# A change to a kernel

A Trainium2 kernel in Tile. Each change is traced through the code before it is run; then its result is given, and at the end why.

## The inputs

From the reference program:

~~~python
D_MODEL = 1024
BATCH = 1
SEQ = 256
DEPTH = 1
A_HEADS = 8
A_HEAD_DIM = 128
IDX_HEADS = 8
IDX_DIM = 64
TOPK_MAX = 256
Q_BLOCK = 128
REL_BUCKETS = 32
REL_MAX_DIST = 128
B_HEADS = 8
B_HEAD_DIM = D_MODEL // B_HEADS
B_CHUNK = 64
C_HEADS = 4
C_QK_DIM = 256
C_V_DIM = 512
C_CHUNK = 128
N_GROUPS = 4
EXPERTS_PER_GROUP = 8
N_EXPERTS = N_GROUPS * EXPERTS_PER_GROUP
EXPERT_TOPK = 2
D_EXPERT = 512
EPS = 1e-6
A_WIDTH = A_HEADS * A_HEAD_DIM
B_WIDTH = B_HEADS * B_HEAD_DIM
C_QK_WIDTH = C_HEADS * C_QK_DIM
C_V_WIDTH = C_HEADS * C_V_DIM
IN_SPLITS = (A_WIDTH, A_WIDTH, A_WIDTH, IDX_HEADS * IDX_DIM, IDX_DIM, IDX_HEADS,
             B_WIDTH, B_WIDTH, B_WIDTH, B_WIDTH,
             C_QK_WIDTH, C_QK_WIDTH, C_V_WIDTH, C_V_WIDTH,
             D_MODEL, D_MODEL, D_MODEL)
N_IN = sum(IN_SPLITS)
DEPTH_2 = 2
N_A = DEPTH_2 // 2
N_B = DEPTH_2 - N_A
D_FF = ((8 * D_MODEL // 3 + 127) // 128) * 128
FFN_RES_SCALE = 0.5
D_A = 2 * D_MODEL
CHUNK = 128
SGU_GROUPS = 8
def setup_inputs(seed=0):
    out = dict(first_inputs(seed))
    for name, value in second_inputs(seed + 1).items():
        if name != "x":
            out[name + "_2"] = value
    return out
def setup_inputs(seed=0):
    import zlib
    import numpy as np
    out = dict(_drawn_inputs(seed))
    spreads = {}
    factors = {'norm2_g': 2.765,
     'hgrn_norm_g': 4.145,
     'router_group_b': 64.0,
     'router_expert_b': 8.0,
     'ffn_norm_2': 3.866,
     'mix_norm_2': 3.916,
     'a_ln_g_2': 33.074,
     'a_ln_b_2': 32.238,
     'a_b_s_2': 4.81,
     'kv_norm_2': 20.349,
     'final_norm_2': 8.328}
    for name, (base, spread) in spreads.items():
        noise = np.random.default_rng([zlib.crc32(name.encode()), seed]).standard_normal(out[name].shape)
        drawn = base * np.exp(spread * noise) if base else spread * noise
        out[name] = jnp.asarray(drawn.astype(out[name].dtype))
    for name, factor in factors.items():
        out[name] = (out[name] * factor).astype(out[name].dtype)
    return out
~~~

## The kernel

This version passes the check below. Parts that the changes do not touch are left out, as marked.

~~~python
import numpy as np
from contextlib import ExitStack, contextmanager
import concourse.bass as bass
import concourse.tile as tile
from concourse import mybir
from concourse.bass import ds
F32 = mybir.dt.float32
F32R = mybir.dt.float32r
I32 = mybir.dt.int32
U8 = mybir.dt.uint8
AF = mybir.ActivationFunctionType
OP = mybir.AluOpType
AX = mybir.AxisListType
PSUM = bass.MemoryType.PSUM
DRAM = bass.MemoryType.DRAM
D = 1024
S = 256
KT = D // 128
NEG = -1.0e38
REPL = -3.4e38
EPS = 1e-6
NE = 32
DE = 512
CAP = 64
DFF = 2816
NF = DFF // 128
AH = 8
BH = 8
CH = 4
# ... lines 30 to 36 stand in the diff
PADS = 320, 128, 128, 224
BESIDE = 8
TCK = dict(schedule_with_timeline_sim=True)
def pack_b(w):
    k, n = w.shape
    return w.reshape(k // 128, 128, n // 256, 256).transpose(2, 1, 0, 3).reshape(n // 256, 128, -1)
def pack_a(w):
    k, n = w.shape
    return w.reshape(k // 512, 4, 128, n // 512, 512).transpose(3, 0, 2, 1, 4).reshape(-1, 128, 2048)
def pack_o(w):
    k = w.shape[0]
    return w.reshape(k // 256, 2, 128, 1024).transpose(0, 2, 1, 3).reshape(k // 256, 128, 2048)
def col(v):
    return v.reshape(-1, 128).T
def constants():
    p = np.arange(128)
    out = {}
    ident = np.eye(128, dtype=np.float32)
    out["ident"] = ident
    out["anti"] = np.ascontiguousarray(ident[::-1])
# ... lines 57 to 98 left out
def pack(inp):
# ... lines 100 to 139 left out
    a["w_e"] = np.concatenate([eg, eu, ed], 1)
# ... lines 141 to 157 left out
class Program:
# ... lines 159 to 184 left out
    def stage(self, ap, n=2048):
        if self.ahead:
            return self.ahead.pop(0)
        ws = self.stg.tile([128, 2048], F32, name="ws", bufs=WS)
        self.nc.sync.dma_start(ws[:, :n], ap)
        return ws
    def whl(self, dt, last, o=0):
        t = self.stg.tile([128, 2112], dt, name="whd", bufs=1) if last else self.stg.tile([128, 2112], dt, name="whl", bufs=WHL - 1)
        return t[:, o:o + 2048]
# ... lines 194 to 199 left out
    def load_split(self, ap, kt, n=2048, o=0):
        nc = self.nc
        ws = self.stage(ap, n)
# ... lines 203 to 208 left out
        for i in range(2):
# ... lines 210 to 212 left out
            else:
                whl = self.whl(F32R, j == WHL - 1, o)
                wh, wl = whl[:, :1024], whl[:, 1024:]
            src = ws[:, i * m:i * m + m]
# ... lines 217 to 219 left out
            for ins, other in zip((w1, w2), behind or ()):
                if other is not None:
                    self.no_sync(ins, other)
# ... lines 223 to 239 left out
    def unit_b(self, ap, hi, lo, kt=KT, n=2, mid=None):
        w = self.weights(ap, kt)
        ps = self.psum.tile([128, n, S], F32, name="mm", tag="mm", bufs=4)
        for j in range(n):
            for k in range(kt):
                ins = self.mm3(ps[:, j], *w(k, j * 128, j * 128 + 128), hi[:, k], lo[:, k], k == 0, k == kt - 1)
                if j and k == 0 and mid is not None:
                    self.no_sync(ins, after)
# ... lines 248 to 250 left out
    def mms(self, n=1, tag="mm"):
        ps = [self.psum.tile([128, 512], F32, name=tag, tag=tag, bufs=4) for _ in range(n)]
        return ps if n > 1 else ps[0]
    def block_a(self, aps, hi, lo, mid=None, between=None):
        ps = self.mms(2)
# ... lines 256 to 269 left out
    def acc4(self):
        return [[self.psum.tile([128, 512], F32, name="bg", tag="bg", bufs=4) for _ in range(2)] for _ in range(2)]
    def unit_o(self, acc, ap, pairs, first, last, mid=None):
# ... lines 273 to 277 left out
        def mms(k, t, h):
            ts = slice(t * 128, t * 128 + 128)
            return self.mm3(acc[t][h], pairs[k][0][:, ts], pairs[k][1][:, ts], *w(k, h * 512, h * 512 + 512), first and k == 0, last and k == 1)
# ... lines 281 to 300 left out
    def rms(self, junk, name="rs"):
# ... lines 302 to 304 left out
        for t in range(2):
            ins = nc.scalar.activation(junk, self.x[:, t], AF.Square, accum_out=ss[:, t:t + 1])
            if self.edge:
                self.chain(self.edge[1], ins)
# ... lines 309 to 312 left out
    def rms_twice(self, junk, gain):
        nc, small = self.nc, self.small
# ... lines 315 to 317 left out
        for i in range(2):
            for t in range(2):
                ins = nc.scalar.activation(junk, self.x[:, t], AF.Square, accum_out=ss[:, i, t:t + 1])
                if i == 0:
                    self.chain(self.edge[1], ins)
# ... lines 323 to 336 left out
    def xt_split(self, specs, ahead=()):
        nc = self.nc
        def tile_of(t):
# ... lines 340 to 351 left out
            for k in range(KT):
                ins = nc.tensor.transpose(pss[k % 2][:, (k // 2) * 128:(k // 2) * 128 + 128],
                                          self.x[:, t, k * 128:k * 128 + 128], self.ident)
            if edge and t == 0:
                if self.rest:
                    self.no_sync(self.rest(), ins)
                self.rest = None
                self.res(1, 0)
            for gain, hi, lo in specs:
                for k in range(KT):
# ... lines 362 to 368 left out
                    if edge:
                        self.chain(edge[0], l)
                        self.chain(edge[1], h)
# ... lines 372 to 386 left out
    def row(self, pool, ap, n=1024, name="row", **kw):
# ... lines 388 to 390 left out
    def run(self):
        tc, nc, d = self.tc, self.nc, self.d
        with ExitStack() as es:
            self.main = es.enter_context(tc.tile_pool(name="main", bufs=1))
            self.small = es.enter_context(tc.tile_pool(name="small", bufs=1))
            self.pad(self.small, PADS[0], "pad0")
            self.stg = es.enter_context(tc.tile_pool(name="stg", bufs=3))
# ... lines 398 to 412 left out
            self.cc = main.tile([128, d["cols"].shape[1]], F32, name="cc")
# ... lines 414 to 416 left out
            self.rowp = es.enter_context(tc.tile_pool(name="rowp", bufs=1))
            self.km = self.rowp.tile([128, 320], F32, name="km")
            eights = ExitStack()
            self.exs = eights.enter_context(tc.tile_pool(name="exs", bufs=1))
            self.slots = [self.exs.tile([128, 2048], F32, name="wp")]
            self.units = [(2 * p + j, u) for p in range(NE // 2) for u in range(6) for j in range(2)]
            self.nload = self.nuse = 0
            self.once = {}
            self.pad(self.exs, PADS[1], "pad1")
            self.b8p = eights.enter_context(tc.tile_pool(name="b8", bufs=1))
            with tc.tile_pool(name="mix", bufs=1) as self.mix:
                self.hybrid()
            fg = self.row(self.rowp, d["rows"][0:1], name="fg", tag="row", bufs=2)
            self.experts()
            eights.close()
            self.whx = es.enter_context(tc.tile_pool(name="whx", bufs=1))
            self.pad(self.whx, PADS[2], "pad2")
            self.ffn(0, fg)
            self.dbg("f0", self.x)
            with tc.tile_pool(name="sgu", bufs=1) as self.sgup:
                self.sgu()
            self.dbg("m0", self.x)
            self.ffn(1)
            self.kvp = es.enter_context(tc.tile_pool(name="kv", bufs=1))
            with tc.tile_pool(name="kvt", bufs=1) as kvt:
                self.ffn(2, between=self.kv(kvt))
            self.dbg("f1", self.x)
            with tc.tile_pool(name="sb", bufs=1) as self.sbp:
                self.stick()
            self.dbg("m1", self.x)
            g = self.row(self.rowp, d["rows"][1:2], name="fing", tag="row", bufs=2)
            self.ffn(3)
# ... lines 449 to 455 stand in the diff
        def finish(t, h):
            o = self.x[:, t, h * 512:h * 512 + 512]
            self.chain(order, nc.vector.scalar_tensor_tensor(o, o, rs[:, t:t + 1], g[:, h * 512:h * 512 + 512], op0=OP.mult, op1=OP.mult))
            nc.sync.dma_start(self.out[t * 128:t * 128 + 128, h * 512:h * 512 + 512], o)
        for t in range(2):
            if t:
                self.rest()
            for h in range(2):
                self.res(t, h)
            for h in range(2):
                nc.scalar.activation(junk, self.x[:, t, h * 512:h * 512 + 512], AF.Square, accum_out=ss[:, t, h:h + 1])
            if t:
                finish(0, 0)
            a, b = ss[:, t, 0:1], ss[:, t, 1:2]
            nc.vector.tensor_scalar(a, a, 1.0 / D, EPS, op0=OP.mult, op1=OP.add)
            self.chain(order, nc.vector.scalar_tensor_tensor(b, b, 1.0 / D, a, op0=OP.mult, op1=OP.add))
            nc.gpsimd.tensor_tensor(out=rs[:, t:t + 1], in0=b, in1=self.mhalf[:, :1], op=OP.pow)
        for t, h in ((0, 1), (1, 0), (1, 1)):
            finish(t, h)
    def ada_first(self, xt):
        nc = self.nc
        units = {}
        for u in range(4):
            for chunk in (1, 0):
                if u or not chunk:
                    ws = self.b8([128, 2048], name="adaf")
                else:
                    ws = self.mix.tile([128, 2048], F32, name="adw", bufs=1)
                units[u, chunk] = ws
                nc.sync.dma_start(ws, self.d["ada"][chunk * 4 + u])
            if u == 2:
                self.load_ahead([self.d["w_b"][0]])
        a1 = self.small.tile([128, KT], F32, name="a1")
        sh1 = self.small.tile([128, KT], F32, name="sh1")
        psum, rows = {}, {}
        pe, dve = [], []
        def row(u, chunk, n):
            ws, pr = units[u, chunk], self.mms(tag="bg")
            for k in range(n, KT):
                self.chain(pe, nc.tensor.matmul(pr[:1, :256], self.sc[:, k:k + 1], ws[:, k * 256:k * 256 + 256],
                                                start=(k == n), stop=(k == KT - 1)))
            r = rows[u, chunk] = self.small.tile([1, 256], F32, name="arow", tag="sqj", bufs=1)
            nc.scalar.copy(r, pr[:1, :256])
        def sums(u, chunk, o, acc=None):
            ps, r = self.mms(tag="bg"), rows.get((u, chunk))
            for j in range(2):
                c = slice(j * 128, j * 128 + 128)
                if acc is not None:
                    self.chain(pe, nc.tensor.matmul(ps[:, j:j + 1], acc[:, c], self.ones[:, 0:1], start=True, stop=r is None))
                if r is not None:
                    self.chain(pe, nc.tensor.matmul(ps[:, j:j + 1], r[:, c], self.ones[:1, 0:1], start=acc is None, stop=True))
# ... lines 507 to 513 stand in the diff
        acc = weigh(0)
        for u in range(4):
            c = slice(2 * u, 2 * u + 2)
            sums(u, 1, a1)
            if u < 3:
                row(u + 1, 1, 0)
            else:
                row(3, 0, 4)
            sums(u, 0, sh1, acc)
            self.chain(dve, nc.vector.scalar_tensor_tensor(a1[:, c], a1[:, c], 1.0, self.cc[:, c], op0=OP.add, op1=OP.mult))
            hs = []
            for k in (2 * u, 2 * u + 1):
                h = self.small.tile([128, S], F32, name="hn", tag="tmp", bufs=2)
                nc.scalar.activation(h, xt[u][:, k % 2], AF.Identity, bias=sh1[:, k:k + 1], scale=a1[:, k:k + 1])
                nc.scalar.copy(self.hi[:, k], h)
                hs.append(h)
            if u < 3:
                acc = weigh(u + 1)
            for k, h in zip((2 * u, 2 * u + 1), hs):
                self.chain(dve, nc.vector.tensor_sub(self.lo[:, k], h, self.hi[:, k].bitcast(F32)))
    def chain(self, order, ins):
        if order:
            self.no_sync(ins, order[-1])
        order.append(ins)
    def no_sync(self, later, earlier):
        self.tc.add_manual_dep(later.ins, earlier.ins.name,
                               mybir.DependencyInfo(mybir.DependencyClass.NoSync, mybir.DependencyReason.DATA),
                               reason="order")
    def weigh_sum(self, ws, acc, n=KT, order=None):
        for k in range(n):
            w, s = ws[:, k * 256:k * 256 + 256], self.sc[:, k:k + 1]
            if k == 0:
                ins = self.nc.vector.tensor_scalar(acc, w, s, None, op0=OP.mult)
            else:
                ins = self.nc.vector.scalar_tensor_tensor(acc, w, s, acc, op0=OP.mult, op1=OP.add)
            if order is not None:
                self.chain(order, ins)
    def sum_rows(self, acc, o, chunk, u):
        nc = self.nc
        ps = self.mms()
        for j in range(2):
            nc.tensor.matmul(ps[:, j:j + 1], acc[:, j * 128:j * 128 + 128], self.ones[:, 0:1], start=True, stop=True)
        nc.vector.tensor_add(o[:, 2 * u:2 * u + 2], ps[:, :2], self.cc[:, 8 + 8 * chunk + 2 * u:10 + 8 * chunk + 2 * u])
    def ada_jobs(self, chunk, done):
        nc = self.nc
        o = self.small.tile([128, KT], F32, name=f"ada{chunk}")
        accs = {}
        def step(u):
            if u == 5:
                done(o)
                return
            if u:
                self.sum_rows(accs[u - 1], o, chunk, u - 1)
            if u == 4:
# ... lines 568 to 574 stand in the diff
        nc = self.nc
        ps = self.mms()
        nc.tensor.transpose(ps[:KT, :128], o, self.ident)
        r = self.small.tile([KT, 128], F32, name="adar", tag="tmp", bufs=2)
        nc.scalar.copy(r, ps[:KT, :128])
        nc.sync.dma_start(self.modscr[chunk:chunk + 1].rearrange("a (n p) -> (a n) p", p=128), r)
    def mod_row(self, pool, chunk, **kw):
        return self.row(pool, self.modscr[chunk:chunk + 1], name=f"row{chunk}", **kw)
    def later_ada(self):
        nc, d = self.nc, self.d
        def scale2(o):
            self.a2c = self.small.tile([128, KT], F32, name="a2c")
            nc.vector.scalar_tensor_tensor(self.a2c, o, 1.0, self.cc[:, 129:137], op0=OP.add, op1=OP.mult)
            rw = self.rw = self.mix.tile([128, KT, 36], F32, name="rw")
            nc.sync.dma_start(rw, d["rw"].rearrange("p (k c) -> p k c", k=KT))
            self.rwa = self.rowp.tile([128, KT, 36], F32, name="rwa")
            nc.vector.tensor_mul(self.rwa, rw, self.a2c[:, :, None].to_broadcast([128, KT, 36]))
        def shift2(o):
            self.sh2c = o
            rb = self.small.tile([1, 36], F32, name="rb")
# ... lines 595 to 610 left out
    def b8(self, shape, dt=F32, name="b8"):
        return self.b8p.tile(shape, dt, name=name, tag="b8", bufs=NB8)
# ... lines 613 to 615 left out
    def hybrid(self):
# ... lines 617 to 621 left out
        xn = self.b8([128, 2, 1024], name="xn")
# ... lines 623 to 636 left out
        iq = self.b8([128, 4, S], name="iq")
# ... lines 638 to 640 left out
        k1 = mix.tile([128, d["k1"].shape[1]], F32, name="k1")
# ... lines 642 to 652 left out
        ps = self.mms()
# ... lines 654 to 656 left out
        ps = self.mms()
# ... lines 658 to 664 left out
        aq = self.b8([128, AH, S], name="aq")
        ak = self.b8([128, AH, S], name="ak")
        av = self.b8([128, 2, 1024], name="av")
# ... lines 668 to 672 left out
        bf = self.b8([128, BH, S], name="bf")
        bq = self.b8([128, BH, S], name="bq")
        self.gemm_b(10, 4, lambda u, ps: nc.scalar.activation(bf[:, 2 * u:2 * u + 2], ps, AF.Sigmoid))
        self.gemm_b(14, 4, lambda u, ps: self.evac(bq[:, 2 * u:2 * u + 2], ps))
        oa = (self.b8([128, AH, S], F32R, name="oah"), self.b8([128, AH, S], F32R, name="oal"))
# ... lines 678 to 680 left out
        mg = self.b8([128, 2, 1024], name="mg")
        self.branch(28, oa, 0, mg, True)
        bi = self.b8([128, 2, 1024], name="bi")
        self.proj_a(4, 2, lambda t, b, ps: self.evac(bi[:, t, b * 512:b * 512 + 512], ps))
        ob = self.b8([128, 2, 1024], name="ob")
        self.proj_a(8, 2, lambda t, b, ps: self.silu_to(ob[:, t, b * 512:b * 512 + 512], ps))
        for _ in self.steps:
            pass
        cq = self.b8([128, CH, 2, S], name="cq")
        ck = self.b8([128, CH, 2, S], name="ck")
# ... lines 691 to 694 left out
        cv = [self.b8([128, 2048], name="cv") for _ in range(2)]
        self.proj_a(12, 4, lambda t, b, ps: self.evac(cv[t][:, b * 512:b * 512 + 512], ps))
        oc = [self.b8([128, 2048], name="oc") for _ in range(2)]
        self.proj_a(20, 4, lambda t, b, ps: self.silu_to(oc[t][:, b * 512:b * 512 + 512], ps))
        for _ in self.steps:
            pass
        at = self.retention_scores(cq, ck)
# ... lines 702 to 711 left out
        while self.jobs:
            self.jobs.pop(0)()
        nc.sync.dma_start(self.km, d["km"])
        mh, ml = self.b8([128, KT, S], F32R, name="mh"), self.b8([128, KT, S], F32R, name="ml")
        self.t_split(lambda c, t: mg[:, t, c * 128:c * 128 + 128], mh, ml, KT)
        acc = self.acc4()
        for u in range(4):
            self.unit_o(acc, d["w_out"][u], [(mh[:, 2 * u + j], ml[:, 2 * u + j]) for j in range(2)], u == 0, u == 3)
        self.residual(acc, self.gt1)
# ... lines 721 to 728 left out
    def silu_to(self, out, ps):
        s = self.small.tile([128, 512], F32, name="tmp", bufs=2)
        self.nc.scalar.activation(s, ps, AF.Sigmoid)
        self.nc.vector.tensor_mul(out, ps, s)
    def branch(self, goff, o, woff, mg, first, nk=2, mid=None):
        nc, d = self.nc, self.d
        sg = self.b8([128, 2, 1024], name="sg")
# ... lines 736 to 745 left out
    def bias_table(self):
# ... lines 747 to 749 left out
        ps = self.psum.tile([128, 512], F32, name="bg", tag="bg", bufs=4)
        nc.tensor.matmul(ps[:AH, :384], rel, self.kk["bucket"][:32], start=True, stop=True)
        g = self.small.tile([AH, 384], F32, name="relg", tag="tmp", bufs=2)
# ... lines 753 to 755 left out
        self.bias = self.b8([128, AH, S], name="bias")
        rev = self.b8([128, AH, S], name="biasr")
# ... lines 758 to 794 left out
    def softmax(self, t, sc, aq, ak):
# ... lines 796 to 798 left out
        p = self.b8([128, AH, S], name="p")
# ... lines 800 to 834 left out
    def gated_decay(self, f, q):
# ... lines 836 to 850 left out
        kk = self.b8([128, BH, S], name="kk")
# ... lines 852 to 856 left out
        att0 = self.b8([128, BH, S], name="att0")
        att1 = self.b8([128, BH, 128], name="att1")
        lev = self.mix.tile([128, 576], U8, name="lev")
        lf = self.b8([128, 576], name="levf")
# ... lines 861 to 907 left out
            for j in range(4):
                nc.tensor.matmul(ps[:, j], kk[:, 4 * g + j, :128], q[:, 4 * g + j, 128:], start=True, stop=True)
            nc.scalar.copy(att0[:, 4 * g:4 * g + 4, 128:], ps)
    def decay_out(self, att, bi, ob):
        nc, mix = self.nc, self.mix
        att0, att1 = att
        out = (self.b8([128, BH, S], F32R, name="obh"), self.b8([128, BH, S], F32R, name="obl"))
        ms = self.small.tile([128, 16], F32, name="msb")
        rs = self.small.tile([128, 16], F32, name="rsb")
        pss = []
        for t in range(2):
            for g in range(2):
                ps = self.psum.tile([128, 4, 128], F32, name="bg", tag="bg", bufs=4)
                pss.append(ps)
                for j in range(4):
                    h = 4 * g + j
                    hc = slice(h * 128, h * 128 + 128)
                    if t == 0:
                        nc.tensor.matmul(ps[:, j], att0[:, h, :128], bi[:, 0, hc], start=True, stop=True)
                    else:
# ... lines 928 to 934 stand in the diff
        nc.gpsimd.tensor_tensor(out=rs, in0=ms, in1=self.mhalf[:, :16], op=OP.pow)
        for t in range(2):
            for g in range(2):
                for j in range(4):
                    h = 4 * g + j
                    hc = slice(h * 128, h * 128 + 128)
                    c = t * 8 + h
                    nc.vector.scalar_tensor_tensor(ob[:, t, hc], pss[2 * t + g][:, j], rs[:, c:c + 1], ob[:, t, hc],
                                                   op0=OP.mult, op1=OP.mult)
        self.t_split(lambda c, t: ob[:, t, c * 128:c * 128 + 128], out[0], out[1], BH, gain=self.cc[:, 128:129])
        self.dbg("obh", out[0].bitcast(F32))
        self.dbg("obl", out[1].bitcast(F32))
        return out
    def rotate(self, a):
        V = self.nc.vector
        cos = self.kk["cos"][:, None, :].to_broadcast([128, CH, S])
        sin = self.kk["sin"][:, None, :].to_broadcast([128, CH, S])
        e, o = a[:, :, 0], a[:, :, 1]
        tmp = self.b8([128, 2, CH, S], name="rot")
        yield V.tensor_mul(tmp[:, 0], o, sin)
        yield V.tensor_mul(tmp[:, 1], e, sin)
        yield V.tensor_mul(e, e, cos)
        yield V.tensor_sub(e, e, tmp[:, 0])
        yield V.tensor_mul(o, o, cos)
        yield V.tensor_add(o, o, tmp[:, 1])
    def retention_scores(self, q, k):
        nc = self.nc
        dec = self.kk["dec"].rearrange("p (h t) -> p h t", h=CH)
        at = self.b8([128, CH, 384], name="attc")
# ... lines 964 to 966 left out
                nc.tensor.matmul(ps[:, :256], k[:, h, z, :128], q[:, h, z], start=(z == 0), stop=(z == 1))
            for z in range(2):
                nc.tensor.matmul(ps[:, 256:], k[:, h, z, 128:], q[:, h, z, 128:], start=(z == 0), stop=(z == 1))
            nc.vector.tensor_mul(at[:, h, :256], ps[:, :256], dec[:, h])
            nc.vector.tensor_mul(at[:, h, 256:], ps[:, 256:], dec[:, h, :128])
        return at
    def retention_out(self):
        return [(self.b8([128, 8, S], F32R, name="och"), self.b8([128, 8, S], F32R, name="ocl")) for _ in range(2)]
    def retention(self, t, at, v, oc):
        nc = self.nc
        ms = self.small.tile([128, CH], F32, name="msc", bufs=2)
        rs = self.small.tile([128, CH], F32, name="rsc", bufs=2)
        pss = []
        for h in range(CH):
            hc = slice(h * 512, h * 512 + 512)
            ps = self.psum.tile([128, 512], F32, name="bg", tag="bg", bufs=4)
            pss.append(ps)
            if t == 0:
                nc.tensor.matmul(ps, at[:, h, :128], v[0][:, hc], start=True, stop=True)
# ... lines 986 to 992 stand in the diff
        for h in range(CH):
            hc = slice(h * 512, h * 512 + 512)
            nc.vector.scalar_tensor_tensor(oc[t][:, hc], pss[h], rs[:, h:h + 1], oc[t][:, hc], op0=OP.mult, op1=OP.mult)
    def retention_turns(self, oc, out):
        yield
        yield
        for i, n in ((0, 2), (2, 2), (4, 1), (5, 1), (6, 1), (7, 1)):
            for g in range(i, i + n):
                z, c = divmod(2 * g, 8)
                self.t_split(lambda j, t: oc[t][:, (2 * g + j) * 128:(2 * g + j) * 128 + 128], out[z][0][:, c:c + 2], out[z][1][:, c:c + 2], 2, tag="bg")
            yield
    def experts(self):
        nc, tc, d, V = self.nc, self.tc, self.d, self.nc.vector
        km, C, exs = self.km, self.cap_limit, self.exs
# ... lines 1007 to 1018 stand in the diff
            def places(q):
                e4 = slice(4 * q, 4 * q + 4)
                ohs[q] = oh = exs.tile([128, 2, 4, CAP], F32R, name="oh", bufs=2)
                V.tensor_tensor(oh, iota[:, None, None, :CAP].to_broadcast([128, 2, 4, CAP]),
                                rank[:, :, e4, None].to_broadcast([128, 2, 4, CAP]), op=OP.is_equal)
                if C < CAP:
                    V.memset(oh[..., C:].bitcast(F32), 0.0)
            def gather(q, ks):
                oh, xg = ohs[q], xgs[q % 2]
                parts = [(hz, t) for t in range(2) for hz in (self.hl, self.hh)]
                for k2 in ks[::2]:
                    ps = self.mms().rearrange("p (k a c) -> p k a c", k=2, a=4)
                    for k in (k2, k2 + 1):
                        for i, (hz, t) in enumerate(parts):
                            self.chain(self.pe, nc.tensor.matmul(ps[:, k - k2], hz[:, t, k * 128:k * 128 + 128], oh[:, t], start=(i == 0), stop=(i == 3)))
                    for k in (k2, k2 + 1):
                        gain, shift = self.a2c[:, k:k + 1], self.sh2c[:, k:k + 1]
                        nc.scalar.activation(xg[:, k], ps[:, k - k2], AF.Identity, bias=shift, scale=gain)
            places(0)
# ... lines 1038 to 1040 left out
            for p in range(NE // 2):
                q, ks = p // 2 + 1, range(4 * (p % 2), 4 * (p % 2) + 4)
                def ahead():
                    if p == 0:
                        places(q)
                    elif p == 1:
                        xgs.append(self.b8([128, KT, 4, CAP], name="xg"))
                        gather(q, range(KT))
                    elif 4 * q < NE:
                        if p % 2 == 0:
                            places(q)
                        gather(q, ks)
                pend = self.pair(p, xgs[p // 2 % 2], ohs[p // 2], gate, yp, pend, ahead, gather)
                if p == P_OVER:
                    self.spread(*pend)
                    pend, self.pe = None, []
                    self.overflow(topi, rgs, iota)
            self.spread(*pend)
            self.warm(3, self.pe, "mm")
            self.residual(yp, self.gt2)
    def warm(self, n, order=None, tag="bg"):
        ps = self.mms(tag=tag)
        for _ in range(n):
            ins = self.nc.tensor.matmul(ps[:, :256], self.ident, self.k0, start=True, stop=True)
            if order is not None:
# ... lines 1066 to 1092 stand in the diff
        j0, e0 = 2 * p % 4, 2 * p
        ps = []
        for z in range(2):
            ps.append(self.mms())
            for u in range(2):
                self.both(ps[z], xg[:, :, j0:j0 + 2], range(4 * u, 4 * u + 4), KT - 1)
                if p == 0 and z == 0 and u == 0:
                    gather(0, range(4, KT))
        a = exs.tile([128, 512], F32, name="act")
        nc.scalar.activation(a, ps[0], AF.Silu)
        V.tensor_mul(a, a, ps[1])
        if pend is not None:
            self.spread(*pend)
        pt = self.mms()
        for ft in range(4):
            self.chain(pe, nc.tensor.transpose(pt[:, ft * 128:ft * 128 + 128], a[:, ft * 128:ft * 128 + 128], self.ident))
        at = self.small.tile([128, 4, 2, CAP], F32, name="actT", tag="tmp", bufs=2)
        nc.scalar.copy(at.rearrange("p a b c -> p (a b c)"), pt)
        po = self.mms()
        o2 = [oh[:, t, j0:j0 + 2].rearrange("p a c -> p (a c)").bitcast(F32) for t in range(2)]
        for t in range(2):
            self.chain(pe, nc.tensor.transpose(po[:, t * 128:t * 128 + 128], o2[t], self.ident))
        for t in range(2):
            self.chain(pe, nc.tensor.matmul(po[:, 256:258], o2[t], gate[:, t, e0:e0 + 2], start=(t == 0), stop=(t == 1)))
        ot = self.exw.tile([128, S], F32R, name="ot", bufs=2)
        gs = self.small.tile([128, 1], F32, name="gsl", bufs=2)
        for j in range(2):
            V.tensor_copy(gs[j * 64:j * 64 + 64], po[j * 64:j * 64 + 64, 256 + j:257 + j])
        nc.scalar.copy(ot, po[:, :S])
        ahead()
        if p == 0:
            self.dhl = self.whl(F32R, True).rearrange("p (a b c) -> p a b c", a=2, b=2)
        dh, dl = self.dhl[:, 0], self.dhl[:, 1]
        for h in range(2):
            pd = self.mms()
            self.both(pd, at, range(4), 3)
            nc.scalar.activation(dh[:, h], pd, AF.Copy, scale=gs)
            V.scalar_tensor_tensor(dl[:, h], pd, gs, dh[:, h].bitcast(F32), op0=OP.mult, op1=OP.subtract)
        return p, dh, dl, ot, yp
    def spread(self, p, dh, dl, ot, yp):
        for h in range(2):
            for t in range(2):
                for i, part in enumerate((dl, dh)):
                    self.chain(self.pe, self.nc.tensor.matmul(yp[t][h], ot[:, t * 128:t * 128 + 128], part[:, h],
                                                              start=(p == 0 and i == 0), stop=(p == NE // 2 - 1 and i == 1)))
    def route(self, km):
# ... lines 1139 to 1148 stand in the diff
        nc.gpsimd.tensor_copy(ones, self.ones)
        earlier = self.exs.tile([128, 128], F32R, name="before_r")
        nc.gpsimd.tensor_copy(earlier, before)
        pm, two = small.tile([128, 4], F32, name="pm"), sm(8, "two")
        nc.gpsimd.tensor_scalar(pm, iota[:, :4], -100.0, None, op0=OP.add)
        nc.gpsimd.memset(two, -NEG)
        junk = self.exs.tile([128, 512], F32, name="act")
        xT = self.whl(F32, True).rearrange("p (a b c) -> p a b c", a=2, b=KT)
        ss, rs, lg = sm(2, "ssr"), small.tile([128, 2], F32, name="rsr"), sm(36, "lg")
        hh = self.hh = self.hi.rearrange("p (a k) t -> p a (k t)", a=2)
        hl = self.hl = self.lo.rearrange("p (a k) t -> p a (k t)", a=2)
        for h in range(2):
            self.res(0, h)
        pss = [self.mms(2) for _ in range(2)]
        def turn(t, q):
            for k in range(4 * q, 4 * q + 4):
                ins = nc.tensor.transpose(pss[t][q][:, (k % 4) * 128:(k % 4) * 128 + 128], self.x[:, t, k * 128:k * 128 + 128], self.ident)
            self.chain(self.pe, ins)
            return ins
        def evac(t, q):
            c = xT[:, t, 4 * q:4 * q + 4].rearrange("p a b -> p (a b)")
            if q and t:
                self.chain(edge[0], V.tensor_copy(c, pss[t][q]))
            else:
                self.chain(edge[1], nc.scalar.copy(c, pss[t][q]))
        def square(t, h):
            self.chain(edge[1], nc.scalar.activation(junk, self.x[:, t, h * 512:h * 512 + 512], AF.Square, accum_out=ss[:, t, h:h + 1]))
        def logits(t, ks=range(KT)):
            pl = pss[t][0][:, :36]
            for k in ks:
                self.chain(self.pe, nc.tensor.matmul(pl, xT[:, t, k], self.rwa[:, k], start=(k == 0), stop=(k == KT - 1)))
# ... lines 1180 to 1182 left out
            V.scalar_tensor_tensor(ss[:, t, 1:2], ss[:, t, 1:2], 1.0 / D, ss[:, t, 0:1], op0=OP.mult, op1=OP.add)
            ins = nc.gpsimd.tensor_tensor(out=rs[:, t:t + 1], in0=ss[:, t, 1:2], in1=self.mhalf[:, :1], op=OP.pow)
            V.scalar_tensor_tensor(lg[:, t], pl, rs[:, t:t + 1], self.base, op0=OP.mult, op1=OP.add)
            return ins
        turn(0, 0)
        self.no_sync(self.rest(), turn(0, 1))
        self.res(1, 0)
        square(0, 0)
        square(0, 1)
        evac(0, 0)
        evac(0, 1)
        turn(1, 0)
        square(1, 0)
        self.res(1, 1)
        logits(0, range(4))
        evac(1, 0)
        turn(1, 1)
        logits(0, range(4, KT))
        self.chain(edge[1], nc.scalar.activation(hh[:, 0], self.x[:, 0], AF.Copy, scale=rs[:, 0:1]))
        evac(1, 1)
# ... lines 1203 to 1210 stand in the diff
        self.res = self.rest = self.edge = None
        self.dbg("x1", self.x)
        gm, ge, gs, gi, og = sm(1, "gm"), sm(4, "ge"), sm(1, "gs"), sm(1, "gi"), sm(4, "og")
        V.tensor_reduce(gm, lg[:, :, :4], axis=AX.X, op=OP.max)
        V.tensor_tensor(og, lg[:, :, :4], gm.to_broadcast([128, 2, 4]), op=OP.is_equal)
        V.tensor_mul(og, og, pm[:, None].to_broadcast([128, 2, 4]))
        V.tensor_reduce(gi, og, axis=AX.X, op=OP.min)
        V.tensor_tensor(og, pm[:, None].to_broadcast([128, 2, 4]), gi.to_broadcast([128, 2, 4]), op=OP.is_equal)
        og4 = og[:, :, :, None].to_broadcast([128, 2, 4, 8])
        ig, m8, rp, ssel = sm(8, "ig"), sm(8, "m8r"), sm(8, "rp"), sm(8, "ssel")
        ip = small.tile([128, 2, 4, 8], F32, name="ip")
        V.tensor_mul(ip, lg[:, :, 4:].rearrange("p a (g e) -> p a g e", g=4), og4)
        V.tensor_reduce(ig, ip.rearrange("p a g e -> p a e g"), axis=AX.X, op=OP.add)
        for t in range(2):
            V.max(out=m8[:, t], in_=ig[:, t])
        V.tensor_copy(two[:, :, :2], m8[:, :, :2])
        for t in range(2):
            V.match_replace(out=rp[:, t], in_to_replace=two[:, t], in_values=ig[:, t], imm_value=REPL)
        V.tensor_tensor(ssel, rp, ig, op=OP.not_equal)
        sel = small.tile([128, 2, NE], F32R, name="sel")
# ... lines 1231 to 1233 left out
        self.chain(self.pe, nc.tensor.matmul(pk, earlier, sel, start=True, stop=False))
        self.chain(self.pe, nc.tensor.matmul(pk[:, 1], ones, sel[:, 0], start=False, stop=True))
        pt = self.mms()[:, :NE]
        for t in range(2):
            self.chain(self.pe, nc.tensor.matmul(pt, ones, sel[:, t], start=(t == 0), stop=(t == 1)))
# ... lines 1239 to 1247 left out
        def gates():
            ws, den = sm(8, "wsel"), sm(1, "den")
# ... lines 1250 to 1252 left out
            V.tensor_sub(ws, ig, m8[:, :, 0:1].to_broadcast([128, 2, 8]))
            nc.scalar.activation(ws, ws, AF.Exp)
            V.tensor_mul(ws, ws, ssel)
            V.tensor_reduce(den, ws, axis=AX.X, op=OP.add)
            V.tensor_reduce(gs, ge, axis=AX.X, op=OP.add)
            V.tensor_mul(den, den, gs)
            V.reciprocal(den, den)
            V.tensor_mul(ws, ws, den.to_broadcast([128, 2, 8]))
            V.tensor_mul(gate.rearrange("p a (g e) -> p a g e", g=4), og4, ws[:, :, None, :].to_broadcast([128, 2, 4, 8]))
            self.dbg("gate", gate)
            rgs = small.tile([128, NE, 4], F32, name="rgs")
            nc.gpsimd.tensor_copy(rgs[:, :, 0:2], rank.rearrange("p a e -> p e a"))
            nc.gpsimd.tensor_copy(rgs[:, :, 2:4], gate.rearrange("p a e -> p e a"))
            return gate, rgs
        return rank, topi, gates
    def overflow(self, topi, rgs, iota):
        nc, d, tc, exs = self.nc, self.d, self.tc, self.exs
        C = self.cap_limit
        n = nc.values_load(topi[0:1, 0:1], min_val=0, max_val=S)
        rg = self.dram.tile([128, NE, 4], F32, name="rgscr")
        def mm():
            return self.psum.tile([128, 512], F32, name="mm", tag="mm", bufs=4)
        with tc.If(n > C):
            nc.gpsimd.dma_start(rg, rgs)
            with tc.For_i(0, NE) as e:
                with tc.tile_pool(name="ov", bufs=1) as ov:
# ... lines 1279 to 1285 stand in the diff
                        oh, ot = [self.exw.tile([128, S], F32, name="ot", bufs=2).rearrange("p (t s) -> p t s", t=2)
                                  for _ in range(2)]
                        rc = ov.tile([128, 2], F32, name="rc")
                        nc.vector.tensor_scalar(rc, r[:, 0:2], float(-c0), None, op0=OP.add)
                        for t in range(2):
                            nc.vector.tensor_scalar(oh[:, t], iota, rc[:, t:t + 1], None, op0=OP.is_equal)
                        ps = mm()
                        for t in range(2):
                            nc.tensor.transpose(ps[:, t * 128:t * 128 + 128], oh[:, t], self.ident)
                        for t in range(2):
                            nc.tensor.matmul(ps[:, 256:257], oh[:, t], r[:, 2 + t:3 + t], start=(t == 0), stop=(t == 1))
                        nc.vector.tensor_copy(ot, ps[:, :256].rearrange("p (t s) -> p t s", t=2))
                        gs = ov.tile([128, 1], F32, name="ogs")
                        nc.vector.tensor_copy(gs, ps[:, 256:257])
                        pz = [mm() for _ in range(2)]
                        for k in range(KT):
                            ps = mm()[:, :128]
                            parts = [(hz, t) for hz in (self.hh, self.hl) for t in range(2)]
                            for i, (hz, t) in enumerate(parts):
                                nc.tensor.matmul(ps, hz[:, t, k * 128:k * 128 + 128].bitcast(F32), oh[:, t],
                                                 start=(i == 0), stop=(i == 3))
                            xg = ov.tile([128, 128], F32, name="oxg")
# ... lines 1308 to 1311 left out
                        at = self.small.tile([128, 512], F32, name="actT", tag="tmp", bufs=2)
# ... lines 1313 to 1330 left out
    def ffn(self, i, final=None, between=iter(())):
        nc, d = self.nc, self.d
        n = NF // 2
        with self.tc.tile_pool(name="ffn", bufs=1) as fp:
# ... lines 1335 to 1361 left out
            junk = fp.tile([128, 1024], F32, name="xn")
            if final is None:
                rs = self.rms(junk)
            else:
                rs, scale = self.rms_twice(junk, final)
            self.rs = rs
            for t in range(2):
                s = fp.tile([128, S], F32, name="fs", bufs=2)
                nc.scalar.activation(s, ps[t][:, :S], AF.Silu, scale=rs[:, t:t + 1])
                ins = nc.vector.scalar_tensor_tensor(a[:, t], ps[t][:, S:], rs[:, t:t + 1], s, op0=OP.mult, op1=OP.mult)
            acc = self.acc4()
            for u in range(1, n):
# ... lines 1374 to 1383 left out
                if u == 1 and final is not None:
# ... lines 1385 to 1388 left out
                    scale(ins)
# ... lines 1390 to 1393 left out
                self.unit_o(acc, d["w_fo"][i, u - 1], pairs[u - 1], u == 1, False)
            self.unit_o(acc, d["w_fo"][i, n - 1], pairs[n - 1], False, True)
            self.residual(acc, 0.5)
# ... lines 1397 to 1401 left out
        ps = self.mms()[:, :S]
        self.no_sync(nc.tensor.matmul(ps, self.ones, dg, start=True, stop=True), after)
        row = pool.tile([128, S], F32, name="rrow")
        nc.scalar.copy(row, ps)
        return row[:, None, :].to_broadcast([128, 2, S])
    def residual(self, acc, scale):
        nc = self.nc
        self.edge = [], []
        def res(t, h):
            c = slice(h * 512, h * 512 + 512)
            x = self.x[:, t, c]
            if isinstance(scale, float):
                ins = nc.vector.scalar_tensor_tensor(x, acc[t][h], scale, x, op0=OP.mult, op1=OP.add)
            else:
                tmp = self.small.tile([128, 512], F32, name="tmp", bufs=2)
                self.chain(self.edge[0], nc.vector.tensor_mul(tmp, acc[t][h], scale[:, c]))
                ins = nc.vector.tensor_add(x, x, tmp)
            self.chain(self.edge[0], ins)
        self.res = res
    def sgu(self):
        nc, d, sp, small = self.nc, self.d, self.sgup, self.small
# ... lines 1423 to 1469 left out
        acc = self.acc4()
# ... lines 1471 to 1488 left out
        for g in range(G):
            if g + 2 < G:
                mix(g + 2)
            self.unit_o(acc, d["w_so"][g], pairs[g], g == 0, g == G - 1, mid=(lambda: turn(g + 1)) if g + 1 < G else None)
        self.residual(acc, 1.0)
# ... lines 1494 to 1511 left out
        ps = self.block_a([d["w_kv"][0], d["w_kv"][1]], kh, kl)
# ... lines 1513 to 1532 left out
    def stick(self):
# ... lines 1534 to 1552 left out
        acc = self.acc4()
# ... lines 1554 to 1558 left out
        def first():
            before = self.last_mm
            ps = self.mms().rearrange("p (a b) -> p a b", a=2)
            for j in range(2):
                for t in range(2):
                    ins = nc.tensor.transpose(ps[:, j, t * 128:t * 128 + 128], q0[:, t, j * 128:j * 128 + 128], self.ident)
                    self.no_sync(ins, before)
            qs[0] = sp.tile([128, 2, S], F32, name="qT", bufs=3)
            nc.scalar.copy(qs[0], ps)
            return ins
# ... lines 1569 to 1575 left out
                be = sp.tile([128, 4 * S], F32, name="be", bufs=4)
# ... lines 1577 to 1624 left out
        for g in range(4):
# ... lines 1626 to 1630 left out
            if g:
                self.unit_o(acc, d["w_o"][g - 1], pairs[g - 1], g == 1, False)
        self.unit_o(acc, d["w_o"][3], pairs[3], False, True)
        self.residual(acc, 1.0)
# ... lines 1635 to 1640 left out
def build(arrays, out_ap, nc, dbg=None, **kw):
    aps = {n: nc.dram_tensor("in_" + n, v.shape, mybir.dt.from_np(v.dtype), kind="ExternalInput").ap() for n, v in arrays.items()}
# ... lines 1643 to 1653 left out
~~~

## The check

Each version is built for the chip and then run in the instruction-level simulator with its race detector on. The run must end, and the outputs must be finite and agree with the reference within bounds. A version can fail by a data race, a semaphore race, a deadlock, NaN or inf, wrong values, a read of memory that it has not written, or a refusal by the build. The simulator fills memory that was never written with NaN and refuses most reads of bytes that still belong to an earlier tile. Tile gives a tile its slot at its first write; tiles of one tag take their slots in the order in which the code first writes them, while other ready work may be reordered; a deadlock over slots is found when the kernel is built.

## Change 1, to the kernel above

~~~diff
--- before.py
+++ after.py
@@ -30,7 +30,7 @@
 NB8 = 9
 WS, WHL, WH2 = 3, 3, 3
 NE_B8, NE_MIX, NSLOT = 7, 4, 17
-UNIT_X, UNIT_H = 6, 7
+UNIT_Y, UNIT_X, UNIT_H = ONCE = 5, 6, 7
 P_OVER = 7
 ADA_EVERY, ADA_FROM = 3, 6
 FRONT = 4
@@ -449,7 +449,7 @@
             self.last_norm(g)
     def last_norm(self, g):
         nc = self.nc
-        junk = self.small.tile([128, 512], F32, name="sqj", bufs=1)
+        junk = self.small.tile([128, 1024], F32, name="sqj", bufs=1)[:, :512]
         ss = self.small.tile([128, 2, 2], F32, name="ssl")
         rs = self.small.tile([128, 2], F32, name="rsl")
         order = []
@@ -507,7 +507,7 @@
             c = slice(2 * u, 2 * u + 2)
             self.chain(dve, nc.vector.tensor_add(o[:, c], ps[:, :2], self.cc[:, 8 + 8 * chunk + 2 * u:10 + 8 * chunk + 2 * u]))
         def weigh(u):
-            acc = self.small.tile([128, 256], F32, name="acc", bufs=3)
+            acc = self.small.tile([128, 256], F32, name="acc", bufs=2)
             self.weigh_sum(units[u, 0], acc, 4 if u == 3 else KT, dve)
             return acc
         row(0, 1, 0)
@@ -568,7 +568,7 @@
                 return
             ws = self.mix.tile([128, 2048], F32, name="adw", bufs=1)
             nc.sync.dma_start(ws, self.d["ada"][chunk * 4 + u])
-            accs[u] = self.small.tile([128, 256], F32, name="acc", bufs=3)
+            accs[u] = self.small.tile([128, 256], F32, name="acc", bufs=2)
             self.weigh_sum(ws, accs[u])
         return [lambda u=u: step(u) for u in range(6)]
     def ada_row(self, chunk, o):
@@ -928,7 +928,7 @@
                         nc.tensor.matmul(ps[:, j], att0[:, h, 128:], bi[:, 0, hc], start=True, stop=False)
                         nc.tensor.matmul(ps[:, j], att1[:, h], bi[:, 1, hc], start=False, stop=True)
                 for j in range(4):
-                    jk = self.small.tile([128, 512], F32, name="sqj", bufs=1)
+                    jk = self.small.tile([128, 1024], F32, name="sqj", bufs=1)[:, :512]
                     c = t * 8 + 4 * g + j
                     nc.scalar.activation(jk[:, :128], ps[:, j], AF.Square, accum_out=ms[:, c:c + 1])
         nc.vector.tensor_scalar(ms, ms, 1.0 / 128, EPS, op0=OP.mult, op1=OP.add)
@@ -986,7 +986,7 @@
             else:
                 nc.tensor.matmul(ps, at[:, h, 128:256], v[0][:, hc], start=True, stop=False)
                 nc.tensor.matmul(ps, at[:, h, 256:], v[1][:, hc], start=False, stop=True)
-            jk = self.small.tile([128, 512], F32, name="sqj", bufs=1)
+            jk = self.small.tile([128, 1024], F32, name="sqj", bufs=1)[:, :512]
             nc.scalar.activation(jk, ps, AF.Square, accum_out=ms[:, h:h + 1])
         nc.vector.tensor_scalar(ms, ms, 1.0 / 512, EPS, op0=OP.mult, op1=OP.add)
         nc.gpsimd.tensor_tensor(out=rs, in0=ms, in1=self.mhalf[:, :CH], op=OP.pow)
@@ -1007,12 +1007,13 @@
         iota = km[:, 192:320]
         with tc.tile_pool(name="exw", bufs=1) as self.exw:
             self.pe = []
-            self.once[UNIT_X] = self.b8([128, 2048], name="wo")
+            wo = self.b8([128, 2048], name="wo")
             self.slots += [self.b8([128, 2048], name="we") for _ in range(NE_B8)]
             xgs = [self.b8([128, KT, 4, CAP], name="xg")]
             self.slots += [self.exw.tile([128, 2048], F32, name="wx", bufs=NE_MIX) for _ in range(NE_MIX)]
             self.slots += [self.stg.tile([128, 2048], F32, name="ws", bufs=WS) for _ in range(WS)]
             self.slots += [self.whl(F32, False) for _ in range(WHL - 1)]
+            self.wo = wo
             rank, topi, gates = self.route(km)
             yp = self.acc4()
             ohs = {}
@@ -1066,27 +1067,35 @@
                 self.chain(order, ins)
         return ins
     def load_slot(self):
-        while self.nload in (UNIT_X, UNIT_H):
+        while self.nload in ONCE:
             self.nload += 1
         if self.nload < len(self.units):
-            ins = self.nc.sync.dma_start(self.slot(self.nload), self.d["w_e"][self.units[self.nload]])
+            ins = self.nc.sync.dma_start(self.slot(self.nload)[0], self.d["w_e"][self.units[self.nload]])
             self.nload += 1
             return ins
     def slot(self, n):
-        return self.once[n] if n in (UNIT_X, UNIT_H) else self.slots[(n - sum(n > u for u in (UNIT_X, UNIT_H))) % NSLOT]
-    def load_once(self, n):
-        self.nc.sync.dma_start(self.once[n], self.d["w_e"][self.units[n]])
+        return self.once[n] if n in ONCE else [self.slots[(n - sum(n > u for u in ONCE)) % NSLOT]]
+    def load_once(self, n, *pieces):
+        self.once[n] = pieces
+        o = 0
+        for p in pieces:
+            self.nc.sync.dma_start(p, self.d["w_e"][self.units[n]][:, o:o + p.shape[-1]])
+            o += p.shape[-1]
+    def rows_of(self, n, k):
+        o = k * 512
+        for p in self.slot(n):
+            if o < p.shape[-1]:
+                return p[:, o:o + 512]
+            o -= p.shape[-1]
     def both(self, ps, xs, ks, last):
         ns = self.nuse, self.nuse + 1
-        ws = [self.slot(n) for n in ns]
         self.nuse += 2
         for k in ks:
             for j in range(2):
-                o = k % 4 * 512
-                self.chain(self.pe, self.nc.tensor.matmul(ps[j * 64:j * 64 + 64], xs[:, k, j], ws[j][:, o:o + 512],
+                self.chain(self.pe, self.nc.tensor.matmul(ps[j * 64:j * 64 + 64], xs[:, k, j], self.rows_of(ns[j], k % 4),
                                                           start=(k == 0), stop=(k == last)))
         for n in ns:
-            if n not in (UNIT_X, UNIT_H):
+            if n not in ONCE:
                 self.load_slot()
     def pair(self, p, xg, oh, gate, yp, pend, ahead, gather):
         nc, exs, V, pe = self.nc, self.exs, self.nc.vector, self.pe
@@ -1139,10 +1148,12 @@
         nc, d, small = self.nc, self.d, self.small
         V, edge = nc.vector, self.edge
         before, iota = km[:, :128], km[:, 192:320]
-        while self.nload < NSLOT + 2:
-            if self.nload == UNIT_X:
-                self.load_once(UNIT_X)
+        while self.nload < NSLOT + len(ONCE):
+            if self.nload == UNIT_Y:
+                self.load_once(UNIT_X, self.wo)
             self.load_slot()
+        self.load_once(UNIT_Y, small.tile([128, 1024], F32, name="wy", tag="sqj", bufs=1),
+                       *[small.tile([128, 512], F32, name="wz", tag="tmp", bufs=2) for _ in range(2)])
         def sm(n, name):
             return small.tile([128, 2, n], F32, name=name)
         ones = self.exs.tile([128, 128], F32R, name="ones_r")
@@ -1203,8 +1214,7 @@
         self.chain(edge[0], V.scalar_tensor_tensor(hl[:, 0], self.x[:, 0], rs[:, 0:1], hh[:, 0].bitcast(F32), op0=OP.mult, op1=OP.subtract))
         square(1, 1)
         logits(1)
-        self.once[UNIT_H] = self.whl(F32, True)
-        self.load_once(UNIT_H)
+        self.load_once(UNIT_H, self.whl(F32, True))
         self.warm(7, self.pe)
         self.chain(edge[1], nc.scalar.activation(junk[:, :1], self.ones[:, :1], AF.Exp))
         self.chain(edge[1], nc.scalar.activation(hh[:, 1], self.x[:, 1], AF.Copy, scale=rs[:, 1:2]))
@@ -1279,7 +1289,7 @@
                     r = ov.tile([128, 4], F32, name="r")
                     nc.gpsimd.dma_start(r, rg[:, ds(e, 1)].rearrange("p a c -> p (a c)"))
                     def weight(u, c):
-                        w = ov.tile([128, 512], F32, name="ows")
+                        w = self.small.tile([128, 512], F32, name="ows", tag="tmp", bufs=2)
                         nc.gpsimd.dma_start(w, d["w_e"][ds(e, 1), u, :, c:c + 512].rearrange("a p c -> (a p) c"))
                         return w
                     for c0 in range(C, S, 128):
~~~

### Trace

1. Hunks in order.
- Constants: `UNIT_Y, UNIT_X, UNIT_H = ONCE = 5, 6, 7`.
- Tag `sqj` of pool `small` goes from [128,512] to [128,1024], in `last_norm`, `decay_out` and `retention`, sliced back to 512 columns.
- Tag `acc` goes from 3 buffers to 2, in `ada_first` and `ada_jobs`.
- `experts`: tile `wo` is kept as `self.wo`, no longer put in `once` at that point.
- `load_slot`, `slot`, `load_once`, `rows_of` and `both`: a unit can now consist of several pieces.
- `route`: the loop bound is `NSLOT + len(ONCE)`, X is loaded when `nload == UNIT_Y`, and unit 5 is then loaded into one `wy` (tag `sqj`, bufs=1) and two `wz` (tag `tmp`, bufs=2).
- `route`, later: unit 7 is loaded through the new call.
- `overflow`: `ows` moves from pool `ov` to `small`, tag `tmp`.

2. Constants and slot indices. The chained assignment binds both the tuple `ONCE` and the three names. The slot list has 1 + 7 + 4 + 3 + 2 = 17 = NSLOT entries. In `route` the loop runs while `nload < 20`. Units 0..4 go to slots 0..4. At `nload == 5` X is loaded, then `load_slot` skips 5, 6, 7 and loads unit 8 into index (8-3)%17 = 5. Unit 19 goes to index 16, and the loop ends at 20. All 17 slots are filled once. The next load, unit 20, goes to index 17%17 = 0, whose old unit 0 was read by the first `both`. In that call ns = (0, 1), and two `load_slot` calls follow for units 20 and 21 into slots 0 and 1. For ns = (4, 5) one load follows, unit 24 into slot 4. For (6, 7) none follows. For (8, 9) two follow, units 25 and 26, into 22%17 = 5 and 6. The rotation is consistent.

3. Pieces. For unit 5 the widths are 1024, 512, 512, sum 2048. The DMA columns are 0:1024, 1024:1536, 1536:2048. `rows_of(5, 0)` returns wy[0:512], k=1 returns wy[512:1024], k=2 has o = 1024 - 1024 = 0 and returns the first wz, and k=3 has o = 1536 - 1024 - 512 = 0 and returns the second. For a single piece of 2048 the offsets equal the old `k % 4 * 512`. The sources are 128-partition slices of `w_e`. All matmul operands are F32 in SBUF, as before. Values are right.

4. `acc` with two buffers. In `ada_first`, `acc = weigh(0)`, then `sums(0, 0, sh1, acc)` reads it, then `weigh(1)` writes the second. `weigh(2)` needs the first back, whose reader was written before `weigh(1)`. In `ada_jobs` step u calls `sum_rows(accs[u - 1], ...)` before allocating `accs[u]`. At most one is unread at each allocation, so two are enough.

5. `sqj` growth. The slot goes from 2048 to 4096 bytes per partition, and `acc` gives back 1024, so `small` grows by about 1 KiB. The total cannot be formed from the printed lines. The slices `[:, :512]` and `jk[:, :128]` stay in range. `arow` of [1,256] shares the tag and fits.

6. Does `wy` in `sqj` block anything before its release? Its release needs the unit 5 matmuls in `pair(0, ...)`. Between `route` and pair 0 the printed lines use `junk = self.exs.tile(..., name="act")`, not `sqj`. The next `sqj` user printed is in `last_norm`. No block from this tag is visible.

7. Do the two `wz` in `tmp` block anything? The tag has `bufs=2`. The new lines `self.load_once(UNIT_Y, ... for _ in range(2))` write both tiles at the start of `route`, so both slots belong to them once earlier `tmp` tiles are released. The readers are the matmuls of unit 5: `both` is called in pair 0 first with nuse 0, 2, 4, 6, so unit 5 is read in the third call (z=1, u=0), on `ks` 0..3. Nothing releases a `wz` before that.

8. Who else takes `tmp` between? Further down in `route` stands
`for h in range(2): self.res(0, h)`
and later `self.res(1, 0)` and `self.res(1, 1)`. `self.res` was set by `self.residual(acc, self.gt1)` in `hybrid`. Unless the scale is a float, `res` does `tmp = self.small.tile([128, 512], F32, name="tmp", bufs=2)` and writes it by `tensor_mul(tmp, acc[t][h], scale[:, c])`. The assignment of `gt1` is left out, but the other calls pass literal floats such as 0.5 and 1.0, and the gate is handled as a row that is sliced by column, so the tensor branch is the one taken. The name and the variable are both `tmp`, the same tag that `hn`, `adar` and `actT` name explicitly.

9. Follow the order. Tiles of one tag are first written in the order of the code: wz, wz, then res's tmp(0,0). The third tile of a two-slot tag needs the first wz released, which needs the unit 5 matmul. That matmul reads `xs = xg[:, :, 0:2]`. `xg` comes from `gather`, which multiplies `hh`, `hl` by `oh`. `hh[:, 0]` is `activation(hh[:, 0], self.x[:, 0], AF.Copy, ...)`, and `self.x[:, 0]` is finished by `tensor_add(x, x, tmp)` in `res(0, 0)`. So tmp(0,0) waits for wz's release, the release waits for the matmul, and the matmul waits for tmp(0,0). The same matmul is also chained on `self.pe` behind the transposes of `self.x`. The circle is closed.

10. Could reordering escape it, with `res` writing its `tmp` before the DMAs? First writes within a tag keep code order, and the `load_once` call stands before `self.res(0, h)`. The weight DMA is itself ready early. No schedule gets round it.

11. `overflow`. `ows` now rotates with `actT` in two `tmp` slots inside the loop. With `at` live, one slot remains for each weight piece. Whether two pieces are held at once stands in left-out lines. This comes after the point of step 9.

12. The unit 7 load and the `wo` load only change form: `self.whl(F32, True)` is one tile of 2048 columns, and `self.wo` is set before `self.route(km)`, so the name exists when read.

13. Weighing. The slot circle over tag `tmp` is certain on every schedule and met while the kernel is built. A space refusal from 1 KiB of growth is only possible. The forecast is a deadlock found by the build. The remaining doubt is the unseen type of `gt1`.

Verdict before the run: it deadlocks (chance of passing: 4 in 100).

### Result

The version deadlocked.

~~~text
DeadlockException: Deadlock detected!
Tile fg_5074 (needed by I-5075, InstDMACopy from kernel.py::389) is waiting for a slot of tag 'row' of pool 'rowp' (bufs=2); all of that tag's slots are held by row2_3774, row5_4564.
Tile we_5086 (needed by I-5104, InstDMACopy from kernel.py::1073) is waiting for a slot of tag 'b8' of pool 'b8' (bufs=9); all of that tag's slots are held by mh_4917, ml_4918, we_5080, we_5081, we_5082, we_5083, we_5084, we_5085, wo_5079.
Tile whl_5096 (needed by I-5113, InstDMACopy from kernel.py::1073) is waiting for a slot of tag 'whl' (without tag= or offset=, a tile's tag is its name) of pool 'stg' (bufs=2); all of that tag's slots are held by whl_5049, whl_5095.
Tile ws_7563 (needed by I-7564, InstDMACopy from kernel.py::189) is waiting for a slot of tag 'ws' (without tag= or offset=, a tile's tag is its name) of pool 'stg' (bufs=3); all of that tag's slots are held by ws_5092, ws_5093, ws_5094.
Tile tmp_5133 (needed by I-5134, InstTensorTensor from kernel.py::1427) is waiting for a slot of tag 'tmp' (without tag= or offset=, a tile's tag is its name) of pool 'small' (bufs=2); all of that tag's slots are held by wz_5115, wz_5116.
If the tiles on a line above must be live at the same time, raise bufs= for their tag or give some of them another tag.
  line 1661, in kernel: build(arrays, out, nc)
  line 1653, in build: with tile.TileContext(nc, **TCK) as tc:
~~~

## Trying a fix

Steps 8 to 10 found it: `tmp_5133`, needed by I-5134 at line 1427 in `res`, waits for `tmp` slots held by `wz_5115` and `wz_5116`. The repair must load unit 5 after `self.res(1, 1)`; beside the `UNIT_H` load fits, before unit 5's reader.

~~~diff
--- before.py
+++ after.py
@@ -1153,6 +1153,4 @@
                 self.load_once(UNIT_X, self.wo)
             self.load_slot()
-        self.load_once(UNIT_Y, small.tile([128, 1024], F32, name="wy", tag="sqj", bufs=1),
-                       *[small.tile([128, 512], F32, name="wz", tag="tmp", bufs=2) for _ in range(2)])
         def sm(n, name):
             return small.tile([128, 2, n], F32, name=name)
@@ -1215,4 +1213,6 @@
         square(1, 1)
         logits(1)
+        self.load_once(UNIT_Y, small.tile([128, 1024], F32, name="wy", tag="sqj", bufs=1),
+                       *[small.tile([128, 512], F32, name="wz", tag="tmp", bufs=2) for _ in range(2)])
         self.load_once(UNIT_H, self.whl(F32, True))
         self.warm(7, self.pe)
~~~

All four `tmp` tiles of `res` are now first written before `wz`, so their slots free after the additions. The next printed `tmp` user, `actT` in `pair`, follows the unit 5 matmuls. The unit 5 load does not move `nload`, so the slot rotation stays. A left-out `tmp` user in `route`, the larger `sqj` slot, or the left-out part of `overflow` could still fail, but these risks look small. Chance of passing: 84 in 100.

The patched version passed the check.

The run confirms that loading unit 5 after the four `res` calls lets the build and the check pass; the patched version was not run on a chip. It cures the fault and keeps unit 5 in pieces. It gives up the early place of the whole load, and the try's "must load unit 5 after `self.res(1, 1)`" is too strict. `wy` in `sqj` is not in the circle, and by the slot rule one `tmp` slot left free for `res` also breaks it: one `wz` could stay early, or `tmp` could get a third buffer if the space allows. Directly after `self.res(1, 1)` is another place. None of these was run. The doubt about left-out lines brought no failure.

## Why change 1 failed

The rule is the one on slots under "The check": tiles of one tag are first written in code order, so tiles whose readers depend on a later first write of that tag must not fill all of its slots. Before the change no expert weight lay in `tmp`: unit 5 had a slot of the ordinary rotation, and the scratch tiles of `res` waited for no matmul of pair 0.

On a chip. The build stops while the instructions are being ordered, so no program exists and nothing reaches a chip.

The trace in hindsight. The forecast was right. Steps 8 and 9 decided it. Step 8 is false in "the other calls pass literal floats such as 0.5 and 1.0": `self.residual(yp, self.gt2)` in `experts` does not; the tensor branch was inferred, since the assignment of `gt1` is left out, and the message, in which an `InstTensorTensor` of `res` needs a `tmp` tile, confirms it. Step 12 is false in "is one tile of 2048 columns": `whl` returns a 2048-column slice of a [128, 2112] tile. Step 9 is false in that `self.x[:, 0]` is finished in `res(0, 0)`: that call writes columns 0 to 511 and `res(0, 1)` the rest. The circle stands, since `hh[:, 0]` reads both halves. Step 5's space doubt and step 11's doubt about `ows` in `tmp`, which rested on left-out lines, are settled as far as the check goes: the patched version keeps both changes and passes.

To carry over. When a change parks long-lived data in a shared scratch tag, list every later first write of that tag before the data's last reader, helpers called through a closure such as `self.res` included, and check whether that reader depends on one of them while the data leave no slot of the tag free.
